# A change to a kernel

A Trainium2 kernel in raw Bass. Each change is traced through the code before it is run; then its result is given, and at the end why.

## The inputs

From the reference program:

~~~python
D_MODEL = 1024
BATCH = 1
SEQ = 1024
DEPTH = 1
DEC_BATCH = 8
DEC_SEQ = 4
PAST_LEN = 1024
PAGE_SIZE = 128
D_MIX = D_MODEL
D_A = D_MIX // 2
A_GROUPS = 8
A_GDIM = D_A // A_GROUPS
CHUNK = 128
D_B = D_MIX - D_A
NSA_HEADS = 8
HEAD_DIM = D_B // NSA_HEADS
NSA_KV_HEADS = 2
HPG = NSA_HEADS // NSA_KV_HEADS
KV_DIM = NSA_KV_HEADS * HEAD_DIM
CMP_LEN = 32
CMP_STRIDE = 16
CMP_HID = 2 * HEAD_DIM
SEL_BLOCK = 64
SEL_TOP = 16
WINDOW = 512
QBLOCK = 128
REL_BUCKETS = 32
REL_MAX_DIST = 128
MEM_LEN = 256
XA_HEADS = 4
XA_HEAD_DIM = D_MODEL // XA_HEADS
D_FF = 2816
CONV_W = 3
D_IN = 2 * D_A + D_B + 6 * KV_DIM + 3 * NSA_HEADS
NORM_EPS = 1e-6
NEG_INF = -1e30
FORCE_BONUS = 1e4
kernel_name = 'nsa_gmlp_hybrid_step'
~~~

The reference program's inputs, by name, type and shape:

~~~text
x_prompt: float32 [1, 1024, 1024]
x_sample: float32 [8, 4, 1024]
mem_prompt: float32 [1, 256, 1024]
cache_cmp_k: float32 [1, 80, 128, 2, 64]
cache_cmp_v: float32 [1, 80, 128, 2, 64]
cache_sel_k: float32 [1, 80, 128, 2, 64]
cache_sel_v: float32 [1, 80, 128, 2, 64]
cache_win_k: float32 [1, 8, 512, 2, 64]
cache_win_v: float32 [1, 8, 512, 2, 64]
cache_mem_k: float32 [1, 8, 256, 4, 256]
cache_mem_v: float32 [1, 8, 256, 4, 256]
state_conv: float32 [1, 8, 2, 2816]
page_table: int32 [8, 8]
g_mix: float32 [1, 1024]
w_in: float32 [1, 1024, 2328]
w_s: float32 [1, 8, 128, 128]
b_s: float32 [1, 8, 128]
ln_v_g: float32 [1, 512]
ln_v_b: float32 [1, 512]
w_cmp1_k: float32 [1, 32, 64, 128]
b_cmp1_k: float32 [1, 128]
w_cmp2_k: float32 [1, 128, 64]
b_cmp2_k: float32 [1, 64]
pe_cmp_k: float32 [1, 32, 64]
w_cmp1_v: float32 [1, 32, 64, 128]
b_cmp1_v: float32 [1, 128]
w_cmp2_v: float32 [1, 128, 64]
b_cmp2_v: float32 [1, 64]
pe_cmp_v: float32 [1, 32, 64]
rel_bias: float32 [32, 8]
g_a: float32 [1, 512]
g_b: float32 [1, 512]
w_o: float32 [1, 1024, 1024]
g_xa: float32 [1, 1024]
g_mem: float32 [1, 1024]
w_xq: float32 [1, 1024, 1024]
w_mk: float32 [1, 1024, 1024]
w_mv: float32 [1, 1024, 1024]
w_xo: float32 [1, 1024, 1024]
g_ffn: float32 [1, 1024]
w_up: float32 [1, 1024, 2816]
w_gate: float32 [1, 1024, 2816]
conv_w: float32 [1, 3, 2816]
conv_b: float32 [1, 2816]
w_down: float32 [1, 2816, 1024]
g_final: float32 [1024]
~~~

## The kernel

This version passes the check below. Parts that the changes do not touch are left out, as marked.

~~~python
import math
from contextlib import ExitStack
import numpy as np
import concourse.bass as bass
from concourse import mybir
F32 = mybir.dt.float32
F32R = mybir.dt.float32r
I32 = mybir.dt.int32
ALU = mybir.AluOpType
ACT = mybir.ActivationFunctionType
AX = mybir.AxisListType
P = 128
D = 1024
KD = D // P
SEQ = 1024
NS, TS = 8, 4
T = SEQ + NS * TS
TILES = SEQ // P + 1
SROWS = NS * TS
FREE3 = T // 3
DA = 512
# ... lines 22 to 26 left out
NCMP = PAST // CS - 1
# ... lines 28 to 33 left out
FF = 2816
FC = FF // P
NEG = -1e30
EPS = 1e-6
TMW = 2 * DA + 2 * KV + 3 * H
# ... lines 39 to 41 left out
O_W = O_HT + KD * T
BIG = O_W + KD * TMW
O_M = 0
O_FM = O_M + TILES * D
O_VT = O_FM + 8 * T
# ... lines 47 to 49 left out
def rows_of(t):
    return P if t < TILES - 1 else SROWS
class Chain:
    def __init__(self, eng, sem):
        self.eng, self.sem, self.n = eng, sem, 0
# ... lines 55 to 58 left out
def norm_phase(nc, K, tag, tiles, width, gain, dst, loads=None, extra=None):
    parts = D // width
    n = len(tiles)
    S = K.sem
    stat_zero, squares, std_ready = S(f"{tag}_stat_set"), S(f"{tag}_squares"), S(f"{tag}_std")
    rstd_ready, scaled, turned, taken = S(f"{tag}_rstd"), S(f"{tag}_scaled"), S(f"{tag}_turned"), S(f"{tag}_taken")
    arrived = [S(f"{tag}_x{i}") for i in range(n)] if loads else None
    ss, std, rs = K.stat[:, 0, :n * parts], K.stat[:, 1, :n * parts], K.stat[:, 2, :n * parts]
# ... lines 67 to 69 left out
        def _(sp):
            if loads:
                for i, (to, of) in enumerate(loads):
                    sp.dma_start(to, of).then_inc(arrived[i], 16)
            if extra and "sync" in extra:
                extra["sync"](sp)
        @block.gpsimd
        def _(pool):
            if extra and "gpsimd" in extra:
                extra["gpsimd"](pool)
# ... lines 80 to 142 left out
def feature_major(nc, K, tag, w_dram, chunks, ring, src, cols, dst, extra=None):
    S = K.sem
    came = [S(f"{tag}_w{u}") for u in range(2)]
    done = [S(f"{tag}_product{u}") for u in range(2)]
    taken = [S(f"{tag}_taken{u}") for u in range(2)]
    K.fm_taken = taken
    pieces = [(a, min(a + FREE3, cols)) for a in range(0, cols, FREE3)]
    with nc.Block() as block:
        @block.sync
        def _(sp):
            for c in range(chunks):
                u = c % 2
                if c >= 2:
                    sp.wait_ge(done[u], c // 2)
                sp.dma_start(ring[:, u], w_dram[c]).then_inc(came[u], 16)
                if extra and ("sync", c) in extra:
                    extra["sync", c](sp)
            if extra and "sync" in extra:
                extra["sync"](sp)
        @block.tensor
        def _(pe):
            with pe.Fori(0, chunks // 2) as i:
                for u in range(2):
                    pe.wait_ge(came[u], i * 16 + 16)
                    pe.wait_ge(taken[u], i + 1)
                    for s, (a, b) in enumerate(pieces):
                        for k in range(KD):
                            last = nc.tensor.matmul(K.bank[3 * u + s][:, 0:b - a], ring[:, u, k, :], src[:, k, a:b],
                                                    start=k == 0, stop=k == KD - 1)
                    last.then_inc(done[u], 1)
        @block.scalar
        def _(act):
            for u in range(2):
                act.sem_inc(taken[u], 1)
            with act.Fori(0, chunks // 2) as i:
                for u in range(2):
                    act.wait_ge(done[u], i + 1)
                    for s, (a, b) in enumerate(pieces):
                        last = nc.scalar.activation(dst[:, bass.ds(i * 2 + u, 1), a:b].rearrange("p c n -> p (c n)"),
                                                    K.bank[3 * u + s][:, 0:b - a], ACT.Copy)
                    last.then_inc(taken[u], 1)
def projection_weights(K, tag, w_dram):
    w = K.big[:, O_W:O_W + KD * D].rearrange("p (h k n) -> p h k n", h=2, k=KD)
    came = [K.sem(f"{tag}_w{h}") for h in range(2)]
# ... lines 187 to 190 left out
def project_norm(nc, K, tag, weights, src, gain, dst, scratch, before=None, sync=None, split=None, x_came=None):
    S = K.sem
    w, came, _ = weights
    n = TILES
    done, added, squares, link_sem = S(f"{tag}_product"), S(f"{tag}_added"), S(f"{tag}_squares"), S(f"{tag}_dve")
    std2, scaled2, turned2, taken2 = S(f"{tag}_std"), S(f"{tag}_scaled"), S(f"{tag}_turned"), S(f"{tag}_taken")
    std1, scaled1, turned1, taken1 = S(f"{tag}_pre_std"), S(f"{tag}_pre_scaled"), S(f"{tag}_pre_turned"), S(f"{tag}_pre_taken")
    square = scratch[:, 0:D]
    xn2 = scratch[:, D:2 * D]
    xn1 = scratch[:, 2 * D:4 * D].rearrange("p (b n) -> p b n", b=2) if before else None
    ss, std, rs = (K.stat[:, i, :] for i in range(3))
    if split:
        high, low, whole = split
        high_made, low_made = S(f"{tag}_high"), S(f"{tag}_low")
    with nc.Block() as block:
        @block.sync
        def _(sp):
            if sync:
                sync(sp, added)
# ... lines 210 to 244 left out
        def _(act):
# ... lines 246 to 258 left out
            def high_part(t):
                r = rows_of(t)
                for b in range(2):
                    act.wait_ge(taken2, 2 * t + b + 1)
                    nc.scalar.activation(high[:, 4 * b:4 * b + 4, t * P:t * P + r], whole[:, t % 2, 4 * b:4 * b + 4, 0:r],
                                         ACT.Copy).then_inc(high_made, 1)
# ... lines 265 to 282 left out
        def _(pool):
            if split:
                for t in range(n):
                    r = rows_of(t)
                    for b in range(2):
                        pool.wait_ge(high_made, 2 * t + b + 1)
                        at = (slice(None), slice(4 * b, 4 * b + 4), slice(t * P, t * P + r))
                        nc.gpsimd.tensor_tensor(low[at], whole[:, t % 2, 4 * b:4 * b + 4, 0:r], high[at],
                                                ALU.subtract).then_inc(low_made, 1)
# ... lines 292 to 368 left out
def gating_phase(nc, K, I, O):
    S = K.sem
# ... lines 371 to 384 left out
    cuts = [(0, DA), (DA, 2 * DA), (2 * DA, TMW)]
    with nc.Block() as block:
        @block.sync
        def _(sp):
            sp.wait_ge(v_ready, TILES)
            sp.dma_start(O["gmlp_v"], K.M[:SROWS, TILES - 1, DA:D]).then_inc(K.out_sem, 16)
            sp.wait_ge(rest_taken, 2 * TILES)
            sp.dma_start(O["vt"].rearrange("t p n -> p t n"), K.VT[:, 0:8, :]).then_inc(K.out_sem, 16)
            sp.dma_start(O["vt_s"], K.VT[:SROWS, 8, :]).then_inc(K.out_sem, 16)
            sp.wait_ge(sig, 2)
            sp.dma_start(K.gates_dram, K.GT[:SROWS, 8, :]).then_inc(K.gates_sem, 16)
            sp.wait_ge(K.out_sem, 16 * K.outs(3))
            sp.wait_ge(K.gates_sem, 16)
# ... lines 398 to 481 left out
def compress_phase(nc, K, I):
    S = K.sem
# ... lines 484 to 497 left out
    small = [(w2[v], I["w_cmp2"][v]) for v in range(2)] + [(pe_t[v], I["pe_cmp"][v]) for v in range(2)] + \
            [(b1, I["b_cmp1"]), (b2k, I["b2k"]), (b2v, I["b2v"].to_broadcast([P, P]))]
    with nc.Block() as block:
# ... lines 501 to 543 left out
        def _(act):
            act.wait_ge(biased, 2)
            for n, (v, half) in enumerate(rounds):
                m = 2 * NCMP if half is None else 8 * NCMP
                act.wait_ge(first, n + 1)
                if n >= 2:
                    act.wait_ge(second, n - 1)
                nc.scalar.activation(hid[n % 2][:, 0:m], K.bank[n % 2][:, 0:m], ACT.Gelu_apprx_tanh,
                                     bias=hb[:, v:v + 1]).then_inc(hidden, 1)
        @block.tensor
        def _(pe):
# ... lines 555 to 579 left out
            def rows(n):
# ... lines 581 to 586 left out
                for g in range(2):
# ... lines 588 to 590 left out
                    else:
                        for s in range(seqs):
                            at = (g * seqs + s) * NCMP
# ... lines 594 to 607 left out
def sample_attention(nc, K, I):
    S = K.sem
# ... lines 610 to 626 left out
    came_c, zeroed, prep = S("sa_small_came"), S("sa_zeroed"), S("sa_prep")
    pb, bias_done, scores, taken = S("sa_bias_product"), S("sa_bias"), S("sa_scores"), S("sa_scores_taken")
    vch, ach, impt, impu, nmr, exps = S("sa_dve"), S("sa_act"), S("sa_pe_imp"), S("sa_imp_taken"), S("sa_max"), S("sa_exp")
    pready, turned, ptaken, pv, otaken, oscr = S("sa_probs"), S("sa_turned"), S("sa_pt"), S("sa_pv"), S("sa_o"), S("sa_o_dram")
    back = S("sa_o_back")
# ... lines 632 to 658 left out
        def _(pool):
            nc.gpsimd.memset(qbd, 0.0).then_inc(zeroed, 1)
# ... lines 661 to 787 left out
        def _(act):
            for half in range(2):
                act.wait_ge(nmr, 2 * half + 1)
                nc.scalar.activation(SC[:, c_cmp:c_end], SC[:, c_cmp:c_end], ACT.Exp, bias=st[:, 0:1],
                                     accum_out=st[:, 3:4]).then_inc(exps, 1)
                act.wait_ge(nmr, 2 * half + 2)
                nc.scalar.activation(SC[:, 0:c_new + 32], SC[:, 0:c_new + 32], ACT.Exp, bias=st[:, 1:2],
                                     accum_out=st[:, 11:12]).then_inc(exps, 1)
                nc.scalar.activation(SC[:, c_new + 32:c_cmp], SC[:, c_new + 32:c_cmp], ACT.Exp, bias=st[:, 2:3],
                                     accum_out=st[:, 12:13]).then_inc(exps, 1)
def prompt_attention(nc, K, I):
    S = K.sem
# ... lines 800 to 807 left out
    zeroed, steps = S("pa_zeroed"), [S("pa_dve_steps"), S("pa_pe_steps")]
    q_ready = [S(f"pa_q{g}") for g in range(2)]
    scores, s_taken, negmax, exps = S("pa_scores"), S("pa_scores_taken"), S("pa_negmax"), S("pa_exp")
    probs, pv, o_taken, vch = S("pa_probs"), S("pa_pv"), S("pa_o_taken"), S("pa_dve")
    TB = 3
# ... lines 813 to 821 left out
    groups, per = [], [0] * TB
# ... lines 823 to 829 left out
    with nc.Block() as block:
# ... lines 831 to 844 left out
        def _(pool):
            nc.gpsimd.memset(qz[0][64:128, :], 0.0).then_inc(zeroed, 1)
            nc.gpsimd.memset(qz[1][0:64, :], 0.0).then_inc(zeroed, 1)
# ... lines 848 to 900 left out
        def _(dve):
            dve.sem_inc(s_taken, 1)
            count = [0]
            def link(ins, j):
                count[0] += 1
                ins.then_inc(vch, 1)
                dve.wait_ge(vch, j * CHAIN + count[0])
            def add_bias(j, u):
# ... lines 909 to 917 left out
                at = 992 + P * i
# ... lines 919 to 984 left out
def bias_rows(nc, K, I):
    S = K.sem
    came, rows, out, product, set_ = S("bias_came"), S("bias_rows"), S("bias_dram"), S("bias_product"), S("bias_table")
    L = VECS + VECW
    oh = K.top[:BUCKETS + 1, O_M:O_M + L]
    vec = K.top[:H, O_M + L:O_M + 2 * L]
    cuts = [(x, min(x + 512, L)) for x in range(0, L, 512)]
# ... lines 992 to 1016 left out
def memory_values(nc, K, I, O, memt, mkt, mv):
    S = K.sem
    came = [S(f"mv_w{h}") for h in range(2)]
    done, taken = S("mv_product"), S("mv_taken")
    w = K.big[:, O_W:O_W + KD * D].rearrange("p (h k n) -> p h k n", h=2, k=KD)
    with nc.Block() as block:
        @block.sync
        def _(sp):
            for h in range(2):
                sp.dma_start(w[:, h], I["w_mv"][h]).then_inc(came[h], 16)
            sp.dma_start(O["mem_k"], mkt).then_inc(K.out_sem, 16)
            sp.wait_ge(taken, 4)
            sp.dma_start(O["mem_v"].rearrange("t p n -> p t n"), mv).then_inc(K.out_sem, 16)
            K.outs(2)
        @block.tensor
        def _(pe):
            for j in range(4):
                h, t = j // 2, j % 2
                pe.wait_ge(came[h], 16)
                for k in range(KD):
                    last = nc.tensor.matmul(K.bank[j][:, :], memt[:, k, t * P:(t + 1) * P], w[:, h, k, :],
                                            start=k == 0, stop=k == KD - 1)
                last.then_inc(done, 1)
        @block.scalar
        def _(act):
            for j in range(4):
                h, t = j // 2, j % 2
                act.wait_ge(done, j + 1)
                nc.scalar.activation(mv[:, t, h * 512:(h + 1) * 512], K.bank[j][:, :], ACT.Copy).then_inc(taken, 1)
class CrossSample:
    def __init__(self, K):
        S = K.sem
        m, w = K.top[:, O_M:O_FM], K.big[:, O_W:BIG]
        fm = [K.top[:, O_FM + 2048 * i:O_FM + 2048 * (i + 1)] for i in range(4)]
        vt, tail, low, high = K.top[:, O_VT:O_VT + 2048], w[:, 8192:10240], m[:, 0:2048], m[:, 2048:4096]
# ... lines 1052 to 1057 left out
        self.zeroed, self.q_ready = S("xs_zeroed"), S("xs_q")
# ... lines 1059 to 1062 left out
def cross_prompt(nc, K, I, qx, mkt, mv, sample):
    S = K.sem
# ... lines 1065 to 1070 left out
    turned, taken, pv, o_taken, vch = S("xp_turned"), S("xp_turned_taken"), S("xp_pv"), S("xp_o_taken"), S("xp_dve")
    with nc.Block() as block:
        @block.sync
        def _(sp):
            for n in range(4):
                sample.load_keys(sp, I, n)
        @block.gpsimd
        def _(pool):
            nc.gpsimd.memset(sample.qbd, 0.0).then_inc(sample.zeroed, 1)
        @block.tensor
        def _(pe):
# ... lines 1082 to 1091 left out
            for t in range(n):
# ... lines 1093 to 1095 left out
                for b in range(2):
                    if t:
                        pe.wait_ge(taken, 2 * (t - 1) + b + 1)
# ... lines 1099 to 1102 left out
                for b in range(2):
                    pe.wait_ge(taken, 2 * t + b + 1)
# ... lines 1105 to 1114 left out
        def _(dve):
            link = Chain(dve, vch)
            def maxima(t):
# ... lines 1118 to 1122 left out
                nc.vector.tensor_scalar(m[:, 4:8], m[:, 0:4], -(XHD ** -0.5), None, ALU.mult).then_inc(neg, 1)
            maxima(0)
            dve.wait_ge(sample.zeroed, 1)
            for c in range(KD):
                nc.vector.tensor_copy(sample.qbd[:, c, :, 4 * (c // 2):4 * (c // 2) + 4],
                                      qx[:, c, SEQ:T].rearrange("p (n q) -> p n q", n=NS)).then_inc(sample.q_ready, 1)
            for t in range(n):
# ... lines 1130 to 1134 left out
                nc.vector.tensor_tensor(px[t % 2], px[t % 2], m[:, 12:16].unsqueeze(2).to_broadcast([P, XH, MEM]),
                                        ALU.mult).then_inc(probs, 1)
                for b in range(2):
# ... lines 1138 to 1140 left out
                    nc.vector.tensor_copy(pt[t % 2][:, 4 * b:4 * b + 4, :],
                                          K.bank[4 + b][:, :].rearrange("p (b n) -> p b n", b=4)).then_inc(taken, 1)
        @block.scalar
        def _(act):
# ... lines 1145 to 1154 left out
            for t in range(n):
                if t + 1 < n:
                    exp(t + 1)
                for b in range(2):
                    act.wait_ge(pv, 2 * t + b + 1)
                    nc.scalar.activation(K.HT[:, 4 * b:4 * b + 4, t * P:(t + 1) * P],
                                         K.bank[6 + b][:, :].rearrange("p (c n) -> p c n", c=4), ACT.Copy).then_inc(o_taken, 1)
def cross_sample(nc, K, I, sample, weights):
    S = K.sem
# ... lines 1164 to 1166 left out
    neg, exps, probs, turned, taken = S("xs_negmax"), S("xs_exp"), S("xs_probs"), S("xs_turned"), S("xs_turned_taken")
    pv, o_taken, o_turned, o_done, vch = S("xs_pv"), S("xs_o_taken"), S("xs_o_turned"), S("xs_o_done"), S("xs_dve")
    with nc.Block() as block:
# ... lines 1170 to 1186 left out
        def _(pe):
            pe.wait_ge(sample.q_ready, KD)
            for half in range(2):
# ... lines 1190 to 1202 left out
                pe.wait_ge(taken, half + 1)
# ... lines 1204 to 1216 left out
        def _(dve):
            link = Chain(dve, vch)
            for half in range(2):
                dve.wait_ge(k_used, 4 * half + 4)
                link(nc.vector.tensor_reduce(st[:, 0:1], K.bank[0][:, 0:MEM], AX.X, ALU.max))
                nc.vector.tensor_scalar(st[:, 1:2], st[:, 0:1], -(XHD ** -0.5), None, ALU.mult).then_inc(neg, 1)
                dve.wait_ge(exps, half + 1)
                link(nc.vector.reciprocal(st[:, 3:4], st[:, 2:3]))
                nc.vector.tensor_scalar(px, px, st[:, 3:4], None, ALU.mult).then_inc(probs, 1)
                dve.wait_ge(turned, half + 1)
                nc.vector.tensor_copy(pt, K.bank[1][:, 0:2 * P].rearrange("p (m r) -> p m r", m=2)).then_inc(taken, 1)
# ... lines 1228 to 1230 left out
                for c in range(KD):
                    src = K.bank[4 + c // 4][:, (c % 4) * P:(c % 4 + 1) * P].rearrange("p (n r) -> p n r", n=4)[:, :, 4 * (c // 2):4 * (c // 2) + 4]
                    last = nc.vector.tensor_copy(K.HT[:, c, SEQ + 16 * half:SEQ + 16 * half + 16].rearrange("p (n q) -> p n q", n=4), src)
                link(last)
        @block.scalar
        def _(act):
            for half in range(2):
                act.wait_ge(neg, half + 1)
                if half:
# ... lines 1240 to 1408 stand in the diff
                act.wait_ge(squares, t + 1)
# ... lines 1410 to 1438 stand in the diff
        self.n_out += n
        return self.n_out
def program(nc, I, O):
    ctx = ExitStack()
    with ctx:
        K = Places()
        K.n_out, K.page_regs = 0, None
        first_part, K.sems = ExitStack(), []
        def phase_sem(name):
            K.sems.append(first_part.enter_context(nc.semaphore(name)))
            return K.sems[-1]
        K.sem = phase_sem
        sb = lambda name, shape, dt=F32: ctx.enter_context(nc.sbuf_tensor(name, shape, dt))
        K.ident = sb("ident", [P, P])
        K.gains = sb("gains", [P, 5, KD])
        K.GT = sb("gates_by_token", [P, TILES, 3 * H])
        K.GS = sb("gates_by_head", [P, H, TILES - 1, 3])
        K.stat = sb("stat", [P, 3, 3 * TILES])
        K.eps = sb("eps", [P, 1])
# ... lines 1458 to 1466 stand in the diff
        K.bank = [K.ps[:, 512 * b:512 * (b + 1)] for b in range(8)]
        K.ps4 = K.ps[:, 0:2048]
        K.junk = K.ps[:, 3072:4096]
        K.X = x[:, :].rearrange("p (t n) -> p t n", t=TILES)
        K.HT = K.big[:, O_HT:O_W].rearrange("p (k n) -> p k n", k=KD)
        K.M = K.top[:, O_M:O_FM].rearrange("p (t n) -> p t n", t=TILES)
        K.FM = K.top[:, O_FM:O_VT].rearrange("p (c n) -> p c n", c=8)
        K.VT = K.top[:, O_VT:O_TMP].rearrange("p (t n) -> p t n", t=TILES)
        cp = K.top[:, O_CP:TOP]
        K.KCP, K.VCP = cp[:, 0:63], cp[:, 64:192]
        K.KCS = cp[:, 192:696].rearrange("p (n c) -> p n c", n=NS)
# ... lines 1478 to 1484 stand in the diff
            ("outputs_written", "gates_in_dram", "token_major_weights", "gating_operands", "x_came_again"))
        K.slot = [x[:, 0:4096], x[:, 4096:8192], K.big[:, O_HT:O_HT + 4096], K.big[:, O_HT + 4096:O_HT + 8192]]
        K.slot_came = [K.sem(f"pages_slot{i}") for i in range(4)]
        K.windows = [(K.M[:, 0:4, DA:D], K.M[:, 4:8, DA:D]),
                     tuple(K.big[:, O_HT + 8192 + 2048 * i:O_HT + 10240 + 2048 * i].rearrange("p (n t) -> p n t", n=4) for i in range(2))]
        K.windows_came = [K.sem(f"windows{i}") for i in range(2)]
        const_came, eps_set = K.sem("const_came"), K.sem("eps_set")
        with nc.Block() as block:
            @block.sync
            def _(sp):
                sp.dma_start(K.ident[:, :], I["ident"]).then_inc(const_came, 16)
                sp.dma_start(K.gains[:, :, :], I["gains"]).then_inc(const_came, 16)
                sp.wait_ge(const_came, 32)
            @block.gpsimd
            def _(pool):
                nc.gpsimd.memset(K.eps[:, :], EPS).then_inc(eps_set, 1)
                pool.wait_ge(eps_set, 1)
        norm_phase(nc, K, "mix", x_tiles(K), D, K.gains[:, 0, :], K.HT, x_loads(K, I), bias_rows(nc, K, I))
        def states(sp):
            for u in range(2):
                sp.wait_ge(K.fm_taken[u], 5)
            sp.dma_start(O["fm"].rearrange("c p n -> p c n"), K.FM[:, 4:8, :]).then_inc(K.out_sem, 16)
            for v in range(2):
                sp.dma_start(O["win_old"][v], I["win_old"][v][:, TS:WIN, :]).then_inc(K.out_sem, 16)
            K.outs(3)
        ring = K.top[:, O_M:O_M + 2048].rearrange("p (u k n) -> p u k n", u=2, k=KD)
        def small(sp):
# ... lines 1512 to 1522 left out
            def _(pool):
                for s in K.sems:
                    pool.sem_clear(s)
        first_part.close()
        wo = projection_weights(K, "wo", I["w_o"])
        project_norm(nc, K, "wo", wo, K.HT, K.gains[:, 2, :], K.HT, K.top[:, O_FM:O_FM + 4 * D],
                     before=([(K.M[:rows_of(t), t, :], rows_of(t), t * P) for t in range(TILES)], K.gains[:, 1, :]),
                     sync=lambda sp, added: wo[2](sp), x_came=K.x_came)
# ... lines 1531 to 1535 left out
        norm_phase(nc, K, "mem", [(memx[:, t, :], P, t * P) for t in range(2)], D, K.gains[:, 3, :], memt,
                   [(memx[:, t, :], I["mem_prompt"][t]) for t in range(2)])
        ring = K.top[:, O_TMP:O_TMP + 2048].rearrange("p (u k n) -> p u k n", u=2, k=KD)
        feature_major(nc, K, "mk", I["w_mk"], 8, ring, memt, MEM, mkt)
        memory_values(nc, K, I, O, memt, mkt, mv)
        feature_major(nc, K, "xq", I["w_xq"], 8, ring, K.HT, T, K.FM)
        sample, xo = CrossSample(K), projection_weights(K, "xo", I["w_xo"])
# ... lines 1543 to 1573 stand in the diff
    large = exact + (np.log(np.maximum(n, 1) / exact) / math.log(MAXDIST / exact) * (BUCKETS - exact)).astype(np.int64)
    return np.where(n < exact, n, np.minimum(large, BUCKETS - 1))
def constants():
    c = {"ident": np.eye(P)}
    oh = np.zeros((BUCKETS + 1, VECS + VECW))
    d = np.concatenate([np.arange(VECS) - 1023, np.arange(VECW) - 127])
# ... lines 1580 to 1585 left out
    oh = np.zeros((TS, BUCKETS, len(pos)))
# ... lines 1587 to 1613 left out
def kernel(**inputs):
# ... lines 1615 to 1621 left out
    L = {
# ... lines 1623 to 1665 left out
    arrays, I, O = {}, {}, {}
# ... lines 1667 to 1669 left out
        I[n] = nc.dram_tensor(f"in_{n}", a.shape, mybir.dt.from_np(a.dtype), kind="ExternalInput").ap()
    for n, s in shapes.items():
        O[n] = nc.dram_tensor(f"out_{n}", s, F32, kind="ExternalOutput").ap()
# ... lines 1673 to 1691 left out
~~~

## The check

Each version is built for the chip and then run in the instruction-level simulator with its race detector on. The run must end, and the outputs must be finite and agree with the reference within bounds. A version can fail by a data race, a semaphore race, a deadlock, NaN or inf, wrong values, a read of memory that it has not written, or a refusal by the build. The simulator fills memory that was never written with NaN and refuses most reads of bytes that still belong to an earlier tile.

## Change 1, to the kernel above

~~~diff
--- before.py
+++ after.py
@@ -1240,169 +1240,182 @@
                     act.wait_ge(turned, half)
                 nc.scalar.activation(px, K.bank[0][:, 0:MEM], ACT.Exp, bias=st[:, 1:2], scale=XHD ** -0.5,
                                      accum_out=st[:, 2:3]).then_inc(exps, 1)
-def ffn_up(nc, K, I, O, mem, actt, high, low, landing, w_came):
+GRP = 4
+TPAD = TILES * P
+def ffn(nc, K, I, O, mem, high, low, landing, w_came):
     S = K.sem
     sb = lambda name, shape, dt=F32: mem.enter_context(nc.sbuf_tensor(name, shape, dt))
     w_high, w_low = sb("ff_weights_high", [P, 2, KD, P], F32R), sb("ff_weights_low", [P, 2, KD, P], F32R)
-    ext = [sb(f"ff_row{u}", [P, 1074])[:, :] for u in range(2)]
-    ct = [sb(f"ff_conv{u}", [P, T])[:, :] for u in range(2)]
+    a_high, a_low = sb("ff_act_high", [P, GRP, TPAD], F32R), sb("ff_act_low", [P, GRP, TPAD], F32R)
+    d_landing = sb("ff_down", [P, GRP, 256])
+    d_high, d_low = sb("ff_down_high", [P, 2, GRP, 256], F32R), sb("ff_down_low", [P, 2, GRP, 256], F32R)
+    ext, ct = sb("ff_row", [P, 1074])[:, :], sb("ff_conv", [P, T])[:, :]
     cpt = sb("ff_small", [P, 848])
+    g, square = sb("final_gain", [P, D]), sb("final_square", [P, D])
     prev = cpt[:, 0:FC * 16].rearrange("p (c n) -> p c n", c=FC)
     co = cpt[:, 352:352 + FC * 18].rearrange("p (c n) -> p c n", c=FC)
     cwb = cpt[:, 752:752 + FC * 4].rearrange("p (c n) -> p c n", c=FC)
-    cw = [cpt[:, 840 + 4 * u:844 + 4 * u] for u in range(2)]
+    cw = cpt[:, 840:844]
     w_split, low_done = ([S(f"ff_{s}_{x}") for s in ("up", "gate")] for x in ("high", "low"))
-    small, zeroed = S("ff_small_came"), S("ff_zeroed")
+    small, zeroed, padded = S("ff_small_came"), S("ff_zeroed"), S("ff_padded")
     up_done, gate_done, up_taken, gate_taken = S("ff_up"), S("ff_gate"), S("ff_up_taken"), S("ff_gate_taken")
-    conv_done, gelu_done, vch = S("ff_conv"), S("ff_gelu"), S("ff_dve")
+    conv_done, gelu_done, vch = S("ff_conv_done"), S("ff_gelu"), S("ff_dve")
+    act_made, act_split, act_low = S("ff_act"), S("ff_act_high_made"), S("ff_act_low_made")
+    d_came, d_split, d_low_made = S("ff_down_came"), S("ff_down_high_made"), S("ff_down_low_made")
+    down_done, down_taken, gain_came = S("ff_down_product"), S("ff_down_taken"), S("fin_gain")
+    squares, std_ready, rs_ready, y = S("fin_squares"), S("fin_std"), S("fin_rstd"), S("fin_y")
     pieces = [(0, FREE3), (FREE3, 2 * FREE3), (2 * FREE3, T)]
-    LINKS = 7
+    ss, std, rs = (K.stat[:, i, :TILES] for i in range(3))
+    QUARTERS, PRODUCTS, LINKS = 4, 4 * TILES, 6
+    loops = (FC - 1) // GRP
+    left = FC - loops * GRP
+    assert 1 + loops * GRP == FC - 1
+    def at(p, e, each, more):
+        return p * (GRP * each) + (e * each + more)
     with nc.Block() as block:
         @block.sync
         def _(sp):
             sp.dma_start(prev, I["conv_prev"]).then_inc(small, 16)
             sp.dma_start(cwb, I["conv_wb"]).then_inc(small, 16)
-            for c in range(1, FC):
+            sp.dma_start(g[:, :], I["g_final"].to_broadcast([P, D])).then_inc(gain_came, 16)
+            def down_weights(p, q):
+                n = QUARTERS * p + q
+                if n:
+                    sp.wait_ge(d_low_made, n)
+                k = min(GRP, FC - GRP * p)
+                sp.dma_start(d_landing[:, 0:k, :], I["w_down"][q][:, GRP * p:GRP * p + k, :]).then_inc(d_came, 16)
+            for c in range(1, FC + 1):
                 for x, name in enumerate(("w_up", "w_gate")):
-                    sp.wait_ge(low_done[x], c)
-                    sp.dma_start(landing[:, x], I[name][c]).then_inc(w_came[x], 16)
-            sp.wait_ge(conv_done, FC + 2)
+                    if c < FC:
+                        sp.wait_ge(low_done[x], c)
+                        sp.dma_start(landing[:, x], I[name][c]).then_inc(w_came[x], 16)
+                    if c > 1 and c % GRP == 1 or c == FC:
+                        p = (c - 1) // GRP - (c < FC)
+                        for q in range(2 * x, 2 * x + 2):
+                            down_weights(p, q)
+            sp.wait_ge(conv_done, FC)
             sp.dma_start(O["conv"], co).then_inc(K.out_sem, 16)
-            K.outs(1)
-        @block.gpsimd
-        def _(pool):
-            for u in range(2):
-                nc.gpsimd.memset(ext[u][:, 0:2], 0.0).then_inc(zeroed, 1)
-            with pool.Fori(0, FC) as c:
-                for x in range(2):
-                    pool.wait_ge(w_split[x], c + 1)
-                    nc.gpsimd.tensor_tensor(w_low[:, x], landing[:, x], w_high[:, x], ALU.subtract).then_inc(low_done[x], 1)
-        @block.tensor
-        def _(pe):
-            with pe.Fori(0, FC // 2) as i:
-                for u in range(2):
-                    for s, (done, taken) in enumerate(((up_done, up_taken), (gate_done, gate_taken))):
-                        pe.wait_ge(low_done[s], i * 2 + u + 1)
-                        pe.wait_ge(taken, i * 2 + u + 1)
-                        for x, (a, b) in enumerate(pieces):
-                            for k in range(KD):
-                                for n, (w, h) in enumerate(((w_high, high), (w_high, low), (w_low, high))):
-                                    last = nc.tensor.matmul(K.bank[3 * s + x][:, 0:b - a], w[:, s, k, :], h[:, k, a:b],
-                                                            start=k + n == 0, stop=k == KD - 1 and n == 2)
-                        last.then_inc(done, 1)
-        @block.scalar
-        def _(act):
-            act.sem_inc(up_taken, 1)
-            def high_part(s, c):
-                act.wait_ge(w_came[s], c * 16 + 16)
-                nc.scalar.activation(w_high[:, s], landing[:, s], ACT.Copy).then_inc(w_split[s], 1)
-            def chunk(i, u, more):
-                act.wait_ge(up_done, i * 2 + u + 1)
-                if more:
-                    high_part(0, i * 2 + (u + 1))
-                act.wait_ge(conv_done, i * 2 + u + 1)
-                nc.scalar.activation(ext[u][:, 2:2 + FREE3], K.bank[0][:, 0:FREE3], ACT.Copy)
-                nc.scalar.activation(ext[u][:, 2 + FREE3:2 + 2 * FREE3], K.bank[1][:, 0:FREE3], ACT.Copy)
-                nc.scalar.activation(ext[u][:, 2 + 2 * FREE3:2 + SEQ], K.bank[2][:, 0:SEQ - 2 * FREE3], ACT.Copy)
-                nc.scalar.activation(ext[u][:, 1026:1074].rearrange("p (n q) -> p n q", n=NS)[:, :, 2:6],
-                                     K.bank[2][:, SEQ - 2 * FREE3:FREE3].rearrange("p (n q) -> p n q", n=NS),
-                                     ACT.Copy).then_inc(up_taken, 1)
-                act.wait_ge(conv_done, i * 2 + u + 3)
-                nc.scalar.activation(ct[u], ct[u], ACT.Gelu_apprx_tanh).then_inc(gelu_done, 1)
-                if more:
-                    act.wait_ge(gate_done, i * 2 + u + 1)
-                    high_part(1, i * 2 + (u + 1))
-            high_part(0, 0)
-            high_part(1, 0)
-            with act.Fori(0, FC // 2 - 1) as i:
-                chunk(i, 0, True)
-                chunk(i, 1, True)
-            chunk(FC // 2 - 1, 0, True)
-            chunk(FC // 2 - 1, 1, False)
-        @block.vector
-        def _(dve):
-            dve.sem_inc(conv_done, 2)
-            dve.sem_inc(gate_taken, 1)
-            dve.wait_ge(small, 32)
-            dve.wait_ge(zeroed, 2)
-            with dve.Fori(0, FC // 2) as i:
-                n = 0
-                def link(ins):
-                    nonlocal n
-                    n += 1
-                    ins.then_inc(vch, 1)
-                    dve.wait_ge(vch, i * (2 * LINKS) + n)
-                for u in range(2):
-                    c = bass.ds(i * 2 + u, 1)
-                    es = ext[u][:, 1026:1074].rearrange("p (n q) -> p n q", n=NS)
-                    cs = ct[u][:, SEQ:T].rearrange("p (n q) -> p n q", n=NS)
-                    w = [cw[u][:, x:x + 1] for x in range(4)]
-                    link(nc.vector.tensor_copy(cw[u], cwb[:, c, :].rearrange("p a n -> p (a n)")))
-                    link(nc.vector.tensor_copy(es[:, :, 0:2], prev[:, c, :].rearrange("p a (n q) -> p (a n) q", q=2)))
-                    dve.wait_ge(up_taken, i * 2 + u + 2)
-                    nc.vector.tensor_scalar(ct[u][:, 0:SEQ], ext[u][:, 0:SEQ], w[0], w[3], ALU.mult, ALU.add)
-                    link(nc.vector.tensor_scalar(cs, es[:, :, 0:4], w[0], w[3], ALU.mult, ALU.add))
-                    nc.vector.scalar_tensor_tensor(ct[u][:, 0:SEQ], ext[u][:, 1:SEQ + 1], w[1], ct[u][:, 0:SEQ], ALU.mult, ALU.add)
-                    link(nc.vector.scalar_tensor_tensor(cs, es[:, :, 1:5], w[1], cs, ALU.mult, ALU.add))
-                    nc.vector.tensor_copy(co[:, c, 0:2].rearrange("p a n -> p (a n)"), ext[u][:, SEQ:SEQ + 2])
-                    link(nc.vector.tensor_copy(co[:, c, 2:18].rearrange("p a (n q) -> p (a n) q", q=2), es[:, :, 4:6]))
-                    nc.vector.scalar_tensor_tensor(ct[u][:, 0:SEQ], ext[u][:, 2:SEQ + 2], w[2], ct[u][:, 0:SEQ], ALU.mult, ALU.add)
-                    link(nc.vector.scalar_tensor_tensor(cs, es[:, :, 2:6], w[2], cs, ALU.mult, ALU.add))
-                    dve.sem_inc(conv_done, 1)
-                    dve.wait_ge(gelu_done, i * 2 + u + 1)
-                    dve.wait_ge(gate_done, i * 2 + u + 1)
-                    for x, (a, b) in enumerate(pieces):
-                        last = nc.vector.tensor_tensor(actt[:, c, a:b].rearrange("p a n -> p (a n)"), ct[u][:, a:b],
-                                                       K.bank[3 + x][:, 0:b - a], ALU.mult)
-                    link(last)
-                    dve.sem_inc(gate_taken, 1)
-def ffn_down(nc, K, I, O, mem, actt):
-    S = K.sem
-    slot = [mem.enter_context(nc.sbuf_tensor(f"dn_weights{u}", [P, FC, 256], F32)) for u in range(2)]
-    g = mem.enter_context(nc.sbuf_tensor("final_gain", [P, D], F32))
-    square = mem.enter_context(nc.sbuf_tensor("final_square", [P, D], F32))
-    cuts = [0, 4, 8, 15, FC]
-    came = [[S(f"dn_w{u}_{x}") for x in range(4)] for u in range(2)]
-    x_came = [S(f"dn_x{t}") for t in range(TILES)]
-    done, taken, gain_came = S("dn_product"), S("dn_taken"), S("fin_gain")
-    squares, std_ready, rs_ready, y = S("fin_squares"), S("fin_std"), S("fin_rstd"), S("fin_y")
-    per = 2 * TILES
-    ss, std, rs = (K.stat[:, i, :TILES] for i in range(3))
-    with nc.Block() as block:
-        @block.sync
-        def _(sp):
-            for q in range(4):
-                if q >= 2:
-                    sp.wait_ge(done, (q - 1) * TILES)
-                for x in range(4):
-                    sp.dma_start(slot[q % 2][:, cuts[x]:cuts[x + 1], :],
-                                 I["w_down"][q][:, cuts[x]:cuts[x + 1], :]).then_inc(came[q % 2][x], 16)
-                if q == 0:
-                    for t in range(TILES):
-                        sp.dma_start(K.X[:rows_of(t), t, :], K.x_dram[t, :rows_of(t), :]).then_inc(x_came[t], 16)
-            sp.dma_start(g[:, :], I["g_final"].to_broadcast([P, D])).then_inc(gain_came, 16)
             for t in range(TILES):
                 sp.wait_ge(y, t + 1)
                 to = O["y_prompt"][t] if t < TILES - 1 else O["y_sample"]
                 sp.dma_start(to, K.X[:rows_of(t), t, :]).then_inc(K.out_sem, 16)
-            sp.wait_ge(K.out_sem, 16 * K.outs(TILES))
+            sp.wait_ge(K.out_sem, 16 * K.outs(TILES + 1))
+        @block.gpsimd
+        def _(pool):
+            nc.gpsimd.memset(ext[:, 0:2], 0.0).then_inc(zeroed, 1)
+            for x in (a_high, a_low):
+                nc.gpsimd.memset(x[:, :, T:TPAD], 0.0).then_inc(padded, 1)
+            def weights(s, p, e):
+                pool.wait_ge(w_split[s], at(p, e, 1, 1))
+                nc.gpsimd.tensor_tensor(w_low[:, s], landing[:, s], w_high[:, s], ALU.subtract).then_inc(low_done[s], 1)
+            def down(p, q, k=GRP):
+                pool.wait_ge(d_split, p * QUARTERS + (q + 1))
+                nc.gpsimd.tensor_tensor(d_low[:, q % 2, 0:k], d_landing[:, 0:k], d_high[:, q % 2, 0:k],
+                                        ALU.subtract).then_inc(d_low_made, 1)
+            def activation(p, e):
+                pool.wait_ge(act_split, at(p, e, 1, 1))
+                nc.gpsimd.tensor_tensor(a_low[:, e % GRP, 0:T], ct, a_high[:, e % GRP, 0:T], ALU.subtract).then_inc(act_low, 1)
+            for e in range(2):
+                weights(0, 0, e)
+                weights(1, 0, e)
+            activation(0, 0)
+            with pool.Fori(0, loops) as p:
+                for e in range(1, GRP + 1):
+                    weights(0, p, e + 1)
+                    if e == GRP:
+                        down(p, 0)
+                        down(p, 1)
+                    weights(1, p, e + 1)
+                    if e == GRP:
+                        down(p, 2)
+                        down(p, 3)
+                    activation(p, e)
+            down(loops, 0, left)
+            down(loops, 1, left)
+            activation(loops, 1)
+            down(loops, 2, left)
+            down(loops, 3, left)
         @block.tensor
         def _(pe):
-            with pe.Fori(0, 2) as i:
-                for j in range(per):
-                    u, t = j // TILES, j % TILES
-                    pe.wait_ge(taken, i * per + j + 1)
-                    for k in range(FC):
-                        if t == 0 and k in cuts:
-                            pe.wait_ge(came[u][cuts.index(k)], i * 16 + 16)
-                        last = nc.tensor.matmul(K.bank[j % 6][:rows_of(t), 0:256], actt[:, k, t * P:t * P + rows_of(t)],
-                                                slot[u][:, k, :], start=k == 0, stop=k == FC - 1)
+            def up_and_gate(p, e):
+                for s, (done, taken) in enumerate(((up_done, up_taken), (gate_done, gate_taken))):
+                    pe.wait_ge(low_done[s], at(p, e, 1, 1))
+                    if e:
+                        pe.wait_ge(taken, at(p, e, 1, 0))
+                    for x, (a, b) in enumerate(pieces):
+                        for k in range(KD):
+                            for n, (w, h) in enumerate(((w_high, high), (w_high, low), (w_low, high))):
+                                last = nc.tensor.matmul(K.bank[3 * s + x][:, 0:b - a], w[:, s, k, :], h[:, k, a:b],
+                                                        start=k + n == 0, stop=k == KD - 1 and n == 2)
                     last.then_inc(done, 1)
+            def down(p, chunks=GRP):
+                pe.wait_ge(act_low, p * GRP + chunks)
+                for q in range(QUARTERS):
+                    pe.wait_ge(d_low_made, p * QUARTERS + (q + 1))
+                    for t in range(TILES):
+                        n = q * TILES + t
+                        pe.wait_ge(down_taken, p * PRODUCTS + (n + 1))
+                        for k in range(chunks):
+                            for m, (a, w) in enumerate(((a_high, d_high), (a_high, d_low), (a_low, d_high))):
+                                last = nc.tensor.matmul(K.bank[6 + n % 2][:, 0:256], a[:, k, t * P:(t + 1) * P], w[:, q % 2, k, :],
+                                                        start=k + m == 0, stop=k == chunks - 1 and m == 2)
+                        last.then_inc(down_done, 1)
+            pe.wait_ge(padded, 2)
+            up_and_gate(0, 0)
+            with pe.Fori(0, loops) as p:
+                for e in range(1, GRP + 1):
+                    up_and_gate(p, e)
+                down(p)
+            up_and_gate(loops, 1)
+            down(loops, left)
         @block.scalar
         def _(act):
+            def weights(s, p, e):
+                act.wait_ge(w_came[s], at(p, e, 16, 16))
+                nc.scalar.activation(w_high[:, s], landing[:, s], ACT.Copy).then_inc(w_split[s], 1)
+            def down(p, q, k=GRP):
+                if q >= 2:
+                    act.wait_ge(down_done, p * PRODUCTS + (q - 1) * TILES)
+                act.wait_ge(d_came, p * (QUARTERS * 16) + (q + 1) * 16)
+                nc.scalar.activation(d_high[:, q % 2, 0:k], d_landing[:, 0:k], ACT.Copy).then_inc(d_split, 1)
+            def chunk(p, e, k=None, more=True):
+                act.wait_ge(up_done, at(p, e, 1, 1))
+                if more:
+                    weights(0, p, e + 1)
+                if e:
+                    act.wait_ge(conv_done, at(p, e, 1, 0))
+                nc.scalar.activation(ext[:, 2:2 + FREE3], K.bank[0][:, 0:FREE3], ACT.Copy)
+                nc.scalar.activation(ext[:, 2 + FREE3:2 + 2 * FREE3], K.bank[1][:, 0:FREE3], ACT.Copy)
+                nc.scalar.activation(ext[:, 2 + 2 * FREE3:2 + SEQ], K.bank[2][:, 0:SEQ - 2 * FREE3], ACT.Copy)
+                nc.scalar.activation(ext[:, 1026:1074].rearrange("p (n q) -> p n q", n=NS)[:, :, 2:6],
+                                     K.bank[2][:, SEQ - 2 * FREE3:FREE3].rearrange("p (n q) -> p n q", n=NS),
+                                     ACT.Copy).then_inc(up_taken, 1)
+                if k:
+                    down(p, 0, k)
+                    down(p, 1, k)
+                act.wait_ge(conv_done, at(p, e, 1, 1))
+                nc.scalar.activation(ct, ct, ACT.Gelu_apprx_tanh).then_inc(gelu_done, 1)
+                if more:
+                    act.wait_ge(gate_done, at(p, e, 1, 1))
+                    weights(1, p, e + 1)
+                    if k:
+                        down(p, 2, k)
+                        down(p, 3, k)
+                        act.wait_ge(down_done, p * PRODUCTS + PRODUCTS)
+                act.wait_ge(act_made, at(p, e, 1, 1))
+                nc.scalar.activation(a_high[:, e % GRP, 0:T], ct, ACT.Copy).then_inc(act_split, 1)
+            weights(0, 0, 0)
+            weights(1, 0, 0)
+            chunk(0, 0)
+            with act.Fori(0, loops) as p:
+                for e in range(1, GRP + 1):
+                    chunk(p, e, GRP if e == GRP else None)
+            chunk(loops, 1, left, more=False)
+            down(loops, 2, left)
+            down(loops, 3, left)
             for t in range(TILES):
                 r = rows_of(t)
-                act.wait_ge(taken, 6 + 3 * TILES + t + 1)
+                act.wait_ge(down_taken, 2 + loops * PRODUCTS + 3 * TILES + t + 1)
                 if t:
                     act.wait_ge(squares, t)
                 nc.scalar.activation(square[:r, :], K.X[:r, t, :], ACT.Square, accum_out=ss[:r, t:t + 1]).then_inc(squares, 1)
@@ -1410,29 +1423,68 @@
                 nc.scalar.activation(std[:r, t:t + 1], ss[:r, t:t + 1], ACT.Sqrt, bias=K.eps[:r, 0:1], scale=1.0 / D).then_inc(std_ready, 1)
         @block.vector
         def _(dve):
-            dve.sem_inc(taken, 6)
-            def add(q, t):
+            dve.sem_inc(down_taken, 2)
+            dve.wait_ge(small, 32)
+            dve.wait_ge(zeroed, 1)
+            def chunk(p, e):
+                n = 0
+                def link(ins):
+                    nonlocal n
+                    n += 1
+                    ins.then_inc(vch, 1)
+                    dve.wait_ge(vch, at(p, e, LINKS, n))
+                c = bass.ds(p * GRP + e, 1)
+                es = ext[:, 1026:1074].rearrange("p (n q) -> p n q", n=NS)
+                cs = ct[:, SEQ:T].rearrange("p (n q) -> p n q", n=NS)
+                w = [cw[:, x:x + 1] for x in range(4)]
+                link(nc.vector.tensor_copy(cw, cwb[:, c, :].rearrange("p a n -> p (a n)")))
+                link(nc.vector.tensor_copy(es[:, :, 0:2], prev[:, c, :].rearrange("p a (n q) -> p (a n) q", q=2)))
+                dve.wait_ge(up_taken, at(p, e, 1, 1))
+                if e:
+                    dve.wait_ge(act_low, at(p, e, 1, 0))
+                nc.vector.tensor_scalar(ct[:, 0:SEQ], ext[:, 0:SEQ], w[0], w[3], ALU.mult, ALU.add)
+                link(nc.vector.tensor_scalar(cs, es[:, :, 0:4], w[0], w[3], ALU.mult, ALU.add))
+                nc.vector.scalar_tensor_tensor(ct[:, 0:SEQ], ext[:, 1:SEQ + 1], w[1], ct[:, 0:SEQ], ALU.mult, ALU.add)
+                link(nc.vector.scalar_tensor_tensor(cs, es[:, :, 1:5], w[1], cs, ALU.mult, ALU.add))
+                nc.vector.tensor_copy(co[:, c, 0:2].rearrange("p a n -> p (a n)"), ext[:, SEQ:SEQ + 2])
+                link(nc.vector.tensor_copy(co[:, c, 2:18].rearrange("p a (n q) -> p (a n) q", q=2), es[:, :, 4:6]))
+                nc.vector.scalar_tensor_tensor(ct[:, 0:SEQ], ext[:, 2:SEQ + 2], w[2], ct[:, 0:SEQ], ALU.mult, ALU.add)
+                link(nc.vector.scalar_tensor_tensor(cs, es[:, :, 2:6], w[2], cs, ALU.mult, ALU.add))
+                dve.sem_inc(conv_done, 1)
+                dve.wait_ge(gelu_done, at(p, e, 1, 1))
+                dve.wait_ge(gate_done, at(p, e, 1, 1))
+                for x, (a, b) in enumerate(pieces):
+                    last = nc.vector.tensor_tensor(ct[:, a:b], ct[:, a:b], K.bank[3 + x][:, 0:b - a], ALU.mult)
+                last.then_inc(act_made, 1)
+                dve.wait_ge(act_made, at(p, e, 1, 1))
+                dve.sem_inc(gate_taken, 1)
+            def add(p, q, t):
                 x = K.X[:rows_of(t), t, q * 256:(q + 1) * 256]
                 n = q * TILES + t
-                dve.wait_ge(done, n + 1)
-                if q == 0:
-                    dve.wait_ge(x_came[t], 16)
-                nc.vector.tensor_tensor(x, K.bank[n % per % 6][:rows_of(t), 0:256], x, ALU.add).then_inc(taken, 1)
+                dve.wait_ge(down_done, p * PRODUCTS + (n + 1))
+                if q == 0 and t == 0:
+                    dve.wait_ge(down_taken, p * PRODUCTS + 2)
+                nc.vector.tensor_tensor(x, K.bank[6 + n % 2][:rows_of(t), 0:256], x, ALU.add).then_inc(down_taken, 1)
             def norm(t):
                 r = rows_of(t)
                 dve.wait_ge(std_ready, t + 1)
                 nc.vector.reciprocal(rs[:r, t:t + 1], std[:r, t:t + 1]).then_inc(rs_ready, 1)
                 dve.wait_ge(rs_ready, t + 1)
                 nc.vector.scalar_tensor_tensor(K.X[:r, t, :], K.X[:r, t, :], rs[:r, t:t + 1], g[:r, :], ALU.mult, ALU.mult).then_inc(y, 1)
-            for q in range(4):
+            chunk(0, 0)
+            with dve.Fori(0, loops) as p:
+                for e in range(1, GRP + 1):
+                    chunk(p, e)
+                for q in range(QUARTERS):
+                    for t in range(TILES):
+                        add(p, q, t)
+            chunk(loops, 1)
+            dve.wait_ge(gain_came, 16)
+            for q in range(QUARTERS):
                 for t in range(TILES):
-                    if (q, t) == (3, 1):
-                        dve.wait_ge(gain_came, 16)
-                        dve.wait_ge(taken, 6 + 4 * TILES - TILES + 1)
-                    add(q, t)
-                    if q == 3 and t >= 1:
+                    add(loops, q, t)
+                    if q == QUARTERS - 1 and t >= 1:
                         norm(t - 1)
-            dve.wait_ge(taken, 6 + 4 * TILES)
             norm(TILES - 1)
 class Places:
     def outs(self, n):
@@ -1458,9 +1510,9 @@
         K.table = sb("table", [BUCKETS + 1, H])
         K.page_table = sb("pages", [1, NS * NPAGE], I32)
         K.n_pool = I["pool_sel_k"].shape[0]
-        x_place, top_place = ExitStack(), ExitStack()
+        x_place, big_place, top_place = ExitStack(), ExitStack(), ExitStack()
         x = x_place.enter_context(nc.sbuf_tensor("x", [P, TILES * D], F32, side="right"))
-        K.big = x_place.enter_context(nc.sbuf_tensor("big", [P, BIG], F32, side="right"))
+        K.big = big_place.enter_context(nc.sbuf_tensor("big", [P, BIG], F32, side="right"))
         K.top = top_place.enter_context(nc.sbuf_tensor("top", [P, TOP], F32))
         K.tmp = K.top[:, O_TMP:O_TMP + 2 * D]
         K.ps = ctx.enter_context(nc.psum_tensor("ps", [P, 8 * 512], F32))
@@ -1478,7 +1530,6 @@
         K.VCS = cp[:, 696:1720].rearrange("p (n c) -> p n c", n=NS)
         K.vec_dram = nc.dram_tensor("bias_rows", [H, VECS + VECW], F32).ap()
         K.gates_dram = nc.dram_tensor("sample_gates", [SROWS, 3 * H], F32).ap()
-        K.x_dram = nc.dram_tensor("residual_stream", [TILES, P, D], F32).ap()
         K.o_dram = nc.dram_tensor("sample_out", [SROWS, DA], F32).ap()
         K.out_sem, K.gates_sem, K.wtm_sem, K.gating_sem, K.x_came = (
             ctx.enter_context(nc.semaphore(name)) for name in
@@ -1543,31 +1594,22 @@
         cross_prompt(nc, K, I, K.FM, mkt, mv, sample)
         cross_sample(nc, K, I, sample, xo)
         top_place.close()
-        norm_mem, acts_mem, split_mem, down_mem = (ExitStack() for _ in range(4))
+        split_mem, norm_mem = ExitStack(), ExitStack()
         high, low = (split_mem.enter_context(nc.sbuf_tensor(f"ff_in_{n}", [P, KD, T], F32R)) for n in ("high", "low"))
         landing = split_mem.enter_context(nc.sbuf_tensor("ff_weights", [P, 2, KD, P], F32))
         scratch = norm_mem.enter_context(nc.sbuf_tensor("ff_scaled", [P, 2 * D], F32))[:, :]
         whole = norm_mem.enter_context(nc.sbuf_tensor("ff_normed", [P, 2, KD, P], F32))
-        spilled = K.sem("x_in_dram")
         ff_came = [K.sem(f"ff_{name}_came") for name in ("up", "gate")]
-        def spill(sp, added):
+        def first_chunk(sp, added):
             for x, name in enumerate(("w_up", "w_gate")):
                 sp.dma_start(landing[:, x], I[name][0]).then_inc(ff_came[x], 16)
-            for t in range(TILES):
-                sp.wait_ge(added, 2 * t + 2)
-                sp.dma_start(K.x_dram[t, :rows_of(t), :], K.X[:rows_of(t), t, :]).then_inc(spilled, 16)
-            sp.wait_ge(spilled, 16 * TILES)
-        project_norm(nc, K, "xo", xo, K.HT, K.gains[:, 4, :], None, scratch, sync=spill, split=(high, low, whole))
+        project_norm(nc, K, "xo", xo, K.HT, K.gains[:, 4, :], None, scratch, sync=first_chunk, split=(high, low, whole))
         norm_mem.close()
+        big_place.close()
+        with ExitStack() as mem:
+            ffn(nc, K, I, O, mem, high, low, landing, ff_came)
+        split_mem.close()
         x_place.close()
-        actt = acts_mem.enter_context(nc.sbuf_tensor("ff_activations", [P, FC, T], F32, side="right"))
-        with ExitStack() as mem:
-            ffn_up(nc, K, I, O, mem, actt, high, low, landing, ff_came)
-        split_mem.close()
-        K.X = down_mem.enter_context(nc.sbuf_tensor("x_again", [P, TILES, D], F32))
-        ffn_down(nc, K, I, O, down_mem, actt)
-        acts_mem.close()
-        down_mem.close()
 def bucket(dist):
     n = np.maximum(dist, 0)
     exact = BUCKETS // 2
~~~

### Trace

1. Inventory, in diff order.
- `ffn_up` and `ffn_down` become one `ffn`. New buffers: `a_high`/`a_low` (4 slots of 1152), `d_landing`, `d_high`/`d_low` (2 slots), single `ext` and `ct`; `g` and `square` come over from `ffn_down`. New semaphores: `padded`, `act_made`, `act_split`, `act_low`, `d_came`, `d_split`, `d_low_made`, `down_done`, `down_taken`.
- Up uses banks 0-2, gate 3-5, down 6-7.
- The sync program is rewritten, and the gpsimd, tensor, scalar and vector programs are rewritten around `at(p, e, each, more)`.
- The final norm waits on `down_taken`.
- `program` splits `big_place` from `x_place`, drops `x_dram` and the spill, and keeps x on chip.

2. Constants. FC = 22, so `loops` = 21 // 4 = 5, `left` = 2, and the assert 1+20 == 21 holds. Chunk c = 4p+e: first 0, loop 1..20, last (5,1) = 21. `at` gives c*each+more.

3. Space, in bytes per partition. x 36864; `high`+`low` 67584; `landing` 8192; w_high/w_low 16384; a_high/a_low 36864; d_landing 4096; d_high/d_low 16384; ext 4296; ct 4224; cpt 3392; g+square 8192. Sum 206472. Constants: 512+160+864+768+324+4+32+256 = 2920. Total 209392 against about 208 KiB in the Trainium skill's SBUF page, leaving about 3,400. Alignment padding of a few dozen bytes fits. The old up phase held 92928+67584+8192+16384+8592+8448+3392+2920 = 208440, so growth is 952. `big` was entered after x on the right and is closed first; `norm_mem` was entered after `split_mem` and is closed first. Stack order is kept.

4. Up/gate weights. Act `weights(s, c+1)` overwrites `w_high[:, s]` after `up_done` or `gate_done` reaches c+1, so the PE has finished with chunk c. Pool waits `w_split` before writing `w_low`. Sync refills `landing` after `low_done[x]` reaches c, which follows both readers. Pool does chunks 0 and 1, then c+1 before `activation(c)`, the order in which act produces them; the last, at p=4, e=4, is 21.

5. Can the down weights deadlock? Sync at c=5: up landing, p = 1-1 = 0, q 0,1; gate landing; q 2,3. At c=21 p=4; at c=22 p=5 with k=2. Act in chunk 4 does weights(0,5), ext copies, down 0, down 1, Gelu, weights(1,5), down 2, down 3. Pool has weights(0,5), down 0,1, weights(1,5), down 2,3. Sync's q=1 load waits `d_low_made` 1, supplied by act and pool before either needs gate weights 5. The orders agree on all three queues.
For the last group, act does down 0,1, then the activation, then down 2,3; pool's tail has the same order. `d_came` has one load in flight, because load n waits for `d_low_made` n, which act's wait precedes.

6. Can PE, DVE and act block at the first down? PE `down(0)` waits `act_low` 4 (chunks 0..3), produced before chunk 4's pool work. Product 0 needs `down_taken` 1, product 1 needs 2; both come from `sem_inc(down_taken, 2)`. Product 2 needs the first add. DVE reaches adds after chunk 4, needing Gelu and gate 4; act's Gelu stands before its wait on `down_done` 9 for q=2. The PE issued gate 4 before `down`. DVE then multiplies and adds with no further act wait, so q=0 finishes and act resumes. The circle is open.

7. Reuse of `d_high[q % 2]`. q=2 waits `down_done` 36p+9 and q=3 waits 36p+18. The next group's q=0,1 have no own wait, but act has already run `act.wait_ge(down_done, p * PRODUCTS + PRODUCTS)` at e=4; p=5 follows p=4's wait. Pool's `d_low` comes after `d_split`.

8. Activation slots. Chunk 4 goes to slot 0 while `down(0)` reads slots 0..3. Act's same wait on 36 precedes the write to `a_high`, and pool's `a_low` follows `act_split`. Chunks 20 and 21 lie in slots 0 and 1; the last `down` takes k in 0..1 after `act_low` 22. Tile 8 reads columns 1024..1151; 1056..1151 come from the two memsets, awaited by `padded` 2, and chunk writes stop at T.

9. `ct` is now single. DVE writes chunk c after `act_low` c, which follows both act's copy and pool's subtract. Gelu waits `conv_done` c+1; with no initial increment, chunk 0 waits for 1. DVE multiplies after `gelu_done` c+1, and act copies after `act_made` c+1. `ext` is refilled after `conv_done` c. DVE has 6 `link` calls per chunk and LINKS is 6. The earlier unlinked long operations complete before the later linked one on this strict FIFO engine.

10. Banks. For N = 36p+n the PE waits `down_taken` N+1, meaning products through N-2 are taken; 36 is even, so N and n share parity. Up copies touch banks 0-2 under `up_taken`; gate reads of 3-5 finish before `gate_taken`, because DVE waits `act_made` first. Each 256-column output fits one bank.

11. Residual. Does a same-engine read-after-write on X go unordered? At each group's start DVE waits `down_taken` 36p+2, every previous add complete. Within a group the 36 slices are disjoint. The Trainium skill's VectorE page says that the DRAIN does not make a same-engine read-after-write safe, and a wait is here. The removed spill fed only the reload; `x_place` stays open until after `ffn`. The left-out body of `project_norm` is not judged, though the old spill took X right after `added`.

12. Final norm. Act's tile t waits 2+180+27+t+1, exactly the add of (3,t). The old wait before the last `norm` is gone, but `std_ready` 9 depends on act's wait for 218, all adds. `gain_came` is awaited before the adds. `conv_done` 22 guards the `co` output, and `K.outs(TILES + 1)` counts 1+9 DMAs.

13. Operand legality. Copies and subtracts into F32R resemble those already used for w_high/w_low. The new form is a gpsimd memset of 0.0 into an F32R tensor. The Trainium skill does not say whether that is refused; it remains an uncertainty. Activation operands for the down product are full 128-column F32R, both sides the same dtype. `bass.ds` with plain integers 0 and 21 is also new and not shown to be a problem.

14. Weighing. No fault appears in memory, counts or order. The riskiest new access is act's overwrite of slot 0 of `a_high` while the down product may read it; the wait on `down_done` 36(p+1) closes it. The three-pass split keeps both cross terms, so values should stay near full precision. Forecast: a pass, with the F32R memset and the margin of about 3,400 bytes as remaining risks. Forecast: a pass, with the F32R memset and the 3600-byte margin as remaining risks.

Verdict before the run: it passes the check (chance of passing: 77 in 100).

### Result

The version was refused by the build.

~~~text
AssertionError: memset: ap has dtype dt.float32r, which MEMSET cannot write (the compiler back end fails NEFF generation with NCC_IXCG864, an ISA check); memset a float32 bitcast of the access pattern instead, ap.bitcast(dt.float32), which fills it with the constant's float32 bits (a float32r matmul truncates the low 12 mantissa bits of whatever the tile holds)
  line 1715, in kernel: program(nc, I, O)
  line 1610, in program: ffn(nc, K, I, O, mem, high, low, landing, ff_came)
  line 1303, in ffn: @block.gpsimd
  line 1307, in _: nc.gpsimd.memset(x[:, :, T:TPAD], 0.0).then_inc(padded, 1)
~~~

## Trying a fix

Step 13 named this form as its open doubt. Line 1307, in the gpsimd program of `ffn`, memsets `x[:, :, T:TPAD]` of `a_high` and `a_low`, both declared F32R, and the message says MEMSET cannot write float32r. Only the access's dtype has to change to float32.

~~~diff
--- before.py
+++ after.py
@@ -1305,5 +1305,5 @@
             nc.gpsimd.memset(ext[:, 0:2], 0.0).then_inc(zeroed, 1)
             for x in (a_high, a_low):
-                nc.gpsimd.memset(x[:, :, T:TPAD], 0.0).then_inc(padded, 1)
+                nc.gpsimd.memset(x[:, :, T:TPAD].bitcast(F32), 0.0).then_inc(padded, 1)
             def weights(s, p, e):
                 pool.wait_ge(w_split[s], at(p, e, 1, 1))
~~~

A float32 view covers the same bytes, and the bits of 0.0 are all zero, so a float32r matmul reads exact zeros in columns 1056 to 1151. Counts, semaphores and space stay as they were. The other printed memsets write `ext` and `K.eps`, which are F32. What remains is a fault that the refusal hid: the build stopped before most of `ffn`, so its loops and its races are still untested. Chance of passing: 77 in 100.

The patched version passed the check.

The run confirms that the float32 view builds and that the loops, waits and space of `ffn` pass the check; the patched version was not run on a chip. The patch cures the fault and gives up nothing. The forecast's "The other printed memsets write `ext` and `K.eps`" is false: `qbd`, `qz[0]`, `qz[1]` and `sample.qbd` are also memset in printed lines.

## Why change 1 failed

The deciding rule comes from the message: the dtype of the output's access pattern decides whether MEMSET may write it, and float32r is not allowed. Before the change, the feed-forward `F32R` tiles `w_high` and `w_low` were filled only by `activation` and `tensor_tensor`, and the one feed-forward memset, on `ext[u][:, 0:2]`, was float32.

On a chip. The build refuses this version, so no program exists and nothing reaches a chip.

The trace in hindsight. Step 13 reached the line and left it as "an uncertainty". Step 14 kept it as a remaining risk, yet 77 was given for a pass. The printed code gave a warning: the kernel before the change writes its feed-forward `F32R` tiles only by `activation` and `tensor_tensor`, and the new memset is the first printed one whose target is declared `F32R`.

The sums of step 3 (209392 used, about 3,400 left) and the final threshold of 218 in step 12 hold when recounted. Step 9 also holds: each linked operation is followed by a wait on `vch`, and the patched version keeps these lines and passes. Step 8 relied on the two padding memsets as writers of columns 1056 to 1151. They could not be built as written, but in the patched version the same two memsets, through a float32 view, fill those columns.

To carry over. When a change pads or clears a float32r tile, check each instruction that writes it for that output dtype: memset is refused there, while a memset of a float32 bitcast of the same access pattern builds and fills the same bytes.
